# A change to a kernel

A Trainium2 kernel in raw Bass. Each change is traced through the code before it is run; then its result is given, and at the end why.

## The inputs

From the reference program:

~~~python
D_MODEL = 1024
BATCH = 1
SEQ = 512
DEPTH = 1
MEM_LEN = 256
D_MIX = D_MODEL
SSD_DIM = D_MIX // 2
SSD_HEAD_DIM = 64
SSD_HEADS = SSD_DIM // SSD_HEAD_DIM
SSD_GROUPS = 2
SSD_STATE = 64
CONV_K = 4
CHUNK = 128
SB_DIM = D_MIX - SSD_DIM
SB_HEAD_DIM = 64
SB_HEADS = SB_DIM // SB_HEAD_DIM
Q_BLOCK = 128
XA_HEADS = 4
XA_HEAD_DIM = 128
XA_DIM = XA_HEADS * XA_HEAD_DIM
D_FF = 4 * D_MODEL
EPS = 1e-5
GN = SSD_GROUPS * SSD_STATE
CONV_DIM = SSD_DIM + 2 * GN
IN_DIM = SSD_DIM + CONV_DIM + SSD_HEADS + 3 * SB_DIM
DEPTH_2 = 2
CHUNK_2 = 64
N_META = 16
N_MIXERS = 2
EPS_2 = 1e-6
GLA_HEADS = 4
GLA_KEY = D_MODEL // 2
GLA_DK = GLA_KEY // GLA_HEADS
GLA_DV = D_MODEL // GLA_HEADS
GLA_GATE_RANK = 16
GLA_TAU = 16.0
GLA_IN = 2 * GLA_KEY + 2 * D_MODEL
ATT_HEADS = 8
ATT_HEAD_DIM = D_MODEL // ATT_HEADS
KV_LATENT = 256
IDX_HEADS = 8
IDX_DIM = 64
TOPK_MAX = 256
DSA_IN = ATT_HEADS * ATT_HEAD_DIM + KV_LATENT + IDX_HEADS * IDX_DIM + IDX_DIM + IDX_HEADS
REL_BUCKETS = 32
def setup_inputs(seed=0):
    out = dict(first_inputs(seed))
    for name, value in second_inputs(seed + 1).items():
        if name != "x":
            out[name + "_2"] = value
    return out
def setup_inputs(seed=0):
    import zlib
    import numpy as np
    out = dict(_drawn_inputs(seed))
    spreads = {}
    factors = {'norm_xa_g': 8.0, 'norm_mem_g': 6.289, 'dsa_g_kv_2': 4.302}
    for name, (base, spread) in spreads.items():
        noise = np.random.default_rng([zlib.crc32(name.encode()), seed]).standard_normal(out[name].shape)
        drawn = base * np.exp(spread * noise) if base else spread * noise
        out[name] = __import__('jax').numpy.asarray(drawn.astype(out[name].dtype))
    for name, factor in factors.items():
        out[name] = (out[name] * factor).astype(out[name].dtype)
    return out
~~~

## The kernel

This version passes the check below. Parts that the changes do not touch are left out, as marked.

~~~python
from contextlib import ExitStack
import numpy as np
import concourse.bass as bass
from concourse import mybir
F32 = mybir.dt.float32
F32R = mybir.dt.float32r
ALU = mybir.AluOpType
ACT = mybir.ActivationFunctionType
AX = mybir.AxisListType
P = 128
D = 1024
KD = D // P
# ... lines 13 to 25 left out
UNIT = 2048
# ... lines 27 to 30 left out
def swiglu_layers(n, tokens):
    rows = []
    for part, tiles in zip("abc", (8, 8, 6)):
        rows += [(f"up{n}{part}", tiles, 8, 2, tokens, False), (f"dn{n}{part}", 4, tiles, 2, tokens, False)]
    return rows
LAYERS = [
# ... lines 37 to 44 left out
    *swiglu_layers(0, T2),
    ("kw", 1, 8, 1, T2, False), ("qi", 2, 8, 2, S1, False), ("c", 1, 8, 2, T2, False),
    ("aq", 4, 8, 2, S1, False), ("dk", 1, 2, 8, T2, False), ("dv", 1, 2, 5, T2, True),
    ("a_out", 4, 8, 2, S1, False),
# ... lines 49 to 55 stand in the diff
        self.name, self.units, self.kc, self.tpu, self.n, self.token_major = row
        self.unit0, self.tile0 = unit0, tile0
        self.tiles_end = tile0 + self.units * self.tpu
        self.last = row is LAYERS[-1]
        self.quads = QUADS.get(self.name, ())
        self.unrolled = self.name.startswith(("ff1", "up"))
    def tile(self, j, m, i):
        n = self.tile0 + j * self.tpu + m
        return n % 2, n // 2 + i * self.tpu, n + 2 * i * self.tpu
# ... lines 65 to 76 left out
def places(rows):
    out, at = {}, 0
    for name, n in rows:
        out[name] = (at, n)
        at += n
    return out, at
def bucket_runs():
# ... lines 84 to 91 left out
    return [(s, e, int(b[s])) for s, e in zip(cuts[:-1], cuts[1:])], len(rel)
def build(nc, weights, x_t, mem_t, meta_t, cols, consts, w_a2b, rel_t, rel_dram, w_sums, out):
# ... lines 94 to 96 left out
    with ctx:
        def sb(name, shape, dt=F32, scope=ctx):
            return scope.enter_context(nc.sbuf_tensor(name, shape, dt))
# ... lines 100 to 102 left out
        def sem(name):
            if name not in sems:
                sems[name] = ctx.enter_context(nc.semaphore(name))
            return sems[name]
        h = sb("h", [P, KD, T2])
        w_raw = sb("w_raw", [P, 2, UNIT])
# ... lines 109 to 198 left out
        k_all = sb("k_all", [P, KD, T2], scope=after_v)
        p_t = sb("p_t", [P, 2, 4, S1], scope=after_v)
        after_v.close()
# ... lines 202 to 209 stand in the diff
        vt_raw_scope.close()
        vt_lo = sb("vt_lo", [P, 4, 4, HALF], F32R, scope=quad_scope)
        quad_scope.close()
# ... lines 213 to 238 left out
        seen_bias = sb("seen_bias", [P, 2, sum(META + P * n for n in range(1, 5))], scope=phase)
# ... lines 240 to 248 left out
        def link(eng, ins):
            name = f"{eng.engine.name}_chain"
            chains[name] = chains.get(name, 0) + 1
            ins.then_inc(sem(name), 1)
            eng.wait_ge(sem(name), chains[name])
# ... lines 254 to 259 left out
        def one(t, k, a, b):
            return t[:, bass.ds(k, 1), a:b].rearrange("p a n -> p (a n)")
# ... lines 262 to 267 left out
        quad_units = [L.unit0 + u for L in layer.values() for u in L.quads]
        quad_seq = {u: q for q, u in enumerate(quad_units)}
# ... lines 270 to 277 left out
        def w_block(t, unit, a, b):
            return t[:, unit % 2, a * BLOCK_W:b * BLOCK_W]
        def quad_rows(run, t, a, b):
            units = [layer[run[0]].unit0 + u for u in run[1]]
            if t is w_sums:
                t = t[quad_seq[units[0]]:quad_seq[units[-1]] + 1]
            else:
                t = t[units[0]:units[-1] + 1:units[1] - units[0] if len(units) > 1 else 1]
            return t[:, :, a * BLOCK_W:b * BLOCK_W].rearrange("q p n -> p q n")
        def sums_made(group):
            return 16 * sum(len(SUM_RUNS[g]) for g in list(SUM_RUNS)[0:list(SUM_RUNS).index(group) + 1])
        def pool_quad_base(pool, group, *parts):
            for run in SUM_RUNS[group]:
                if run[0][3] in parts:
                    pool.dma_start(quad_rows(run, w_sums, 0, 4), quad_rows(run, weights, 0, 4))\
                        .then_inc(sem("sum_base"), 16)
        def pool_quad_pairs(pool, group):
            pool.wait_ge(sem("sum_base"), sums_made(group))
            for run in SUM_RUNS[group]:
                pool.dma_start(quad_rows(run, w_sums, 3, 4), quad_rows(run, weights, 0, 1), accum_op=ALU.add)\
                    .then_inc(sem("sum_s1"), 16)
                pool.dma_start(quad_rows(run, w_sums, 0, 1), quad_rows(run, weights, 1, 2), accum_op=ALU.add)\
                    .then_inc(sem("sum_s3"), 16)
        def pool_quad_triples(pool, group):
            pool.wait_ge(sem("sum_s1"), sums_made(group))
            for run in SUM_RUNS[group]:
                pool.dma_start(quad_rows(run, w_sums, 1, 2), quad_rows(run, w_sums, 3, 4), accum_op=ALU.add)\
                    .then_inc(sem("sum_s2"), 16)
        def pool_quad_fours(pool, group):
# ... lines 307 to 310 left out
            for run in SUM_RUNS[group]:
                pool.dma_start(quad_rows(run, w_sums, 2, 3), quad_rows(run, w_sums, 1, 2), accum_op=ALU.add)\
                    .then_inc(sem("sum_s4"), 16)
        def sp_unit(sp, unit):
            s, q = unit % 2, quad_seq.get(unit)
            if unit > 1:
                sp.wait_ge(sem("w_lo_ready"), unit - 1)
            if q is None:
                sp.dma_start(w_raw[:, s, :], weights[unit]).then_inc(sem(f"w_loaded{s}"), 16)
                return
            made = sums_made(quad_layer[unit][0:3])
            sp.dma_start(w_raw[:, s, BLOCK_W:], weights[unit][:, BLOCK_W:]).then_inc(sem(f"w_loaded{s}"), 16)
            sp.wait_ge(sem("sum_s1"), made)
            sp.dma_start(w_raw[:, s, 0:BLOCK_W], w_sums[q][:, 3 * BLOCK_W:]).then_inc(sem("quad_s1"), 16)
            if q:
                sp.wait_ge(sem("w_lo_ready"), quad_units[q - 1] + 1)
            sp.wait_ge(sem("sum_s3"), made)
            sp.wait_ge(sem("sum_s4"), made)
            sp.dma_start(w_sum[:, :], w_sums[q][:, 0:3 * BLOCK_W]).then_inc(sem("quad_sums"), 16)
        def quad_hi(act, unit, part, tiles_before):
            q = quad_seq[unit]
            if part == 0:
                act.wait_ge(sem("lin_done"), tiles_before)
                act.wait_ge(sem(f"w_loaded{unit % 2}"), 16 * (unit // 2 + 1))
                nc.scalar.activation(w_block(w_hi, unit, 1, 2), w_block(w_raw, unit, 1, 2), ACT.Copy)\
                    .then_inc(sem("quad_w_hi"), 1)
            elif part == 1:
                nc.scalar.activation(w_block(w_hi, unit, 2, 4), w_block(w_raw, unit, 2, 4), ACT.Copy)\
                    .then_inc(sem("quad_w_hi"), 1)
            elif part == 2:
                act.wait_ge(sem("quad_s1"), 16 * (q + 1))
                nc.scalar.activation(w_block(w_hi, unit, 0, 1), w_block(w_raw, unit, 0, 1), ACT.Copy)\
# ... lines 343 to 354 stand in the diff
            dve.wait_ge(sem("quad_w_hi"), 3 * q + part + 1)
            nc.vector.tensor_tensor(w_block(w_lo, unit, a, b), w_block(w_raw, unit, a, b),
                                    w_block(w_hi, unit, a, b).bitcast(F32), ALU.subtract)\
                .then_inc(sem("quad_w_lo"), 1)
        def for_units(eng, L, body, peel=False):
# ... lines 360 to 369 left out
        def split_width(unit, i):
            if isinstance(i, int):
                L = [L for L in layer.values() if L.unit0 <= unit + 2 * i][-1]
# ... lines 373 to 375 left out
        def split_hi(act, unit, i, tiles_before):
# ... lines 377 to 381 left out
            nc.scalar.activation(w_hi[:, s, 0:n], w_raw[:, s, 0:n], ACT.Copy).then_inc(sem("w_hi_ready"), 1)
        def split_lo(dve, unit, i, does):
            s = unit % 2
            dve.wait_ge(sem("w_hi_ready"), unit + 1 + 2 * i)
            n = split_width(unit, i)
            does.tensor_tensor(w_lo[:, s, 0:n], w_raw[:, s, 0:n], w_hi[:, s, 0:n].bitcast(F32),
                               ALU.subtract).then_inc(sem("w_lo_ready"), 1)
        def next_hi(act, L, j, i):
            if L.last and 2 * i + j == L.units - 1:
                return
            split_hi(act, L.unit0 + j + 1, i, L.tile(j, 0, i)[2])
        def next_lo(dve, L, j, i, does=nc.vector):
# ... lines 394 to 401 left out
        def pe_first_unit(pe, L, hi, lo, N):
            w = [t[:, 0, :].rearrange("p (k n) -> p k n", k=L.kc) for t in (w_hi, w_lo)]
            pe.wait_ge(sem("w_hi_ready"), 1)
# ... lines 405 to 418 left out
        def pe_linear(pe, L, hi, lo, first=0, ready=None, after=None, k_banks=1, between=None, first_unit=0):
            def unit(j, i):
# ... lines 421 to 424 left out
                pe.wait_ge(sem("w_lo_ready"), L.unit0 + j + 1 + 2 * i)
# ... lines 426 to 433 left out
                for m in range(L.tpu):
                    slot, before, _ = L.tile(j, m, i)
                    if not isinstance(before, int) or before:
                        pe.wait_ge(sem(f"lin_taken{slot}"), before)
# ... lines 438 to 470 left out
        def act_evacuate(act, L, tile, after=None):
            def unit(j, i):
                next_hi(act, L, j, i)
                for m in range(L.tpu):
                    do_at(after, 2 * i + j, m)
                    slot, _, n = L.tile(j, m, i)
                    act.wait_ge(sem("lin_done"), n + 1)
                    tile(j, i, m, slot).then_inc(sem(f"lin_taken{slot}"), 1)
            for_units(act, L, unit, after is not None)
        def act_splits(act, L, after=None):
# ... lines 481 to 485 left out
        def dve_splits(dve, L, does=nc.vector, after=None):
# ... lines 487 to 494 left out
        def dve_evacuate(dve, L, tile, after=None):
            def unit(j, i):
# ... lines 497 to 499 left out
                for m in range(L.tpu):
                    slot, _, n = L.tile(j, m, i)
                    dve.wait_ge(sem("lin_done"), n + 1)
                    tile(j, i, m, slot).then_inc(sem(f"lin_taken{slot}"), 1)
# ... lines 504 to 506 left out
        def dve_residual(dve, L, scale=None, N=None, after=None, scale2=None, after_first=None, splits_from=0):
            base = KD * residual_layers.index(L.name)
            def unit(j, i):
# ... lines 510 to 513 left out
                for m in range(L.tpu):
                    slot, before, n = L.tile(j, m, i)
# ... lines 516 to 518 left out
                    if scale is None:
                        nc.vector.tensor_tensor(ht, ht, psum_tile(slot, L.n), ALU.add)\
                            .then_inc(sem(f"lin_taken{slot}"), 1)
                        dve.wait_ge(sem(f"lin_taken{slot}"), before + 1)
                        nc.vector.engine_nop().then_inc(sem("h_added"), 1)
                    elif scale2 is not None:
                        halves = tmp[:, 2, 0:L.n], tmp[:, 3, 0:L.n]
                        nc.vector.tensor_tensor(halves[0], lin[slot][:, 0, 0:L.n], scale, ALU.mult)
                        nc.vector.tensor_tensor(halves[1], lin[slot][:, 1, 0:L.n], scale2, ALU.mult)\
                            .then_inc(sem(f"lin_taken{slot}"), 1)
                        dve.wait_ge(sem(f"lin_taken{slot}"), before + 1)
# ... lines 530 to 532 left out
                    else:
                        out_t = like_psum(tmp[:, 2 + par, 0:L.n], L.n)
                        nc.vector.tensor_tensor(out_t, psum_tile(slot, L.n), like_psum(scale, L.n), ALU.mult)\
                            .then_inc(sem(f"lin_taken{slot}"), 1)
                        dve.wait_ge(sem(f"lin_taken{slot}"), before + 1)
# ... lines 538 to 544 left out
        def act_residual(act, L, N, after=None, splits_from=0):
# ... lines 546 to 594 left out
        def dve_quad_operand(dve, N, j):
# ... lines 596 to 599 left out
            nc.vector.tensor_tensor(vt_lo[:, 1:4, j, 0:hf], vt_raw[:, 1:4, j, 0:hf],
                                    vt_hi[:, 1:4, j, 0:hf].bitcast(F32), ALU.subtract).then_inc(sem("quad_lo"), 1)
# ... lines 602 to 605 left out
        def act_squares(act, N, t, par):
            for q in range(len(N.slots)):
                before = t * len(N.slots) + q
                slot = q if len(N.slots) == 2 else par
                act.wait_ge(sem("square_added"), N.added0 + before - 1)
                nc.scalar.activation(tmp[:, slot, 0:N.n], N.tile(t), ACT.Square,
                                     scale=N.square_scale(t) if q else 1.0).then_inc(sem("square"), 1)
        def dve_operand(dve, N, t):
            dve.wait_ge(sem("operand_hi"), N.tiles0 + t + 1)
            nc.vector.scalar_tensor_tensor(N.lo(t), N.tile(t), N.gain(t), N.hi(t).bitcast(F32),
                                           ALU.mult, ALU.subtract).then_inc(sem("operand_lo"), 1)
        def pool_squares(pool, N, sums_before):
# ... lines 618 to 621 left out
            with pool.Fori(0, N.k * len(N.slots) // 2) as i:
                for s in range(2):
                    before = 2 * i + s
                    pool.wait_ge(sem("square_added"), N.added0 + before)
                    pool.wait_ge(sem("square"), N.squares0 + before + 1)
# ... lines 627 to 634 left out
        TOKEN_SUMS = 300
        def pe_squares(pe, N):
            pe.wait_ge(sem("square_added"), N.added0 + N.k * len(N.slots))
            for q, slot in enumerate(reversed(N.slots)):
# ... lines 639 to 646 left out
                for x, (t0, _) in enumerate(N.tokens):
                    at = (0 if N.n + N.first == T2 else 1, TOKEN_SUMS + x)
# ... lines 649 to 709 left out
            def sem(self, what):
                return sem(f"norm_{what}")
# ... lines 712 to 749 left out
        def dve_norm(dve, N):
            N.wait(dve, "root", 1)
            link(dve, nc.vector.reciprocal(rstd[:, 0:N.n], rstd[:, 0:N.n]))
            def lo(k):
                N.wait(dve, "hi", k + 1)
                nc.vector.tensor_tensor(N.lo(k), tmp[:, 2 + k % 2, 0:N.n], N.hi(k).bitcast(F32),
                                        ALU.subtract).then_inc(N.sem("ready"), 1)
            for k in range(N.k):
# ... lines 758 to 766 left out
                ins = nc.vector.scalar_tensor_tensor(t, N.tiles(k), N.gain(k), rstd[:, 0:N.n],
                                                     ALU.mult, ALU.mult)
                if N.times is not None:
                    link(dve, ins)
                    ins = nc.vector.tensor_tensor(t, t, N.times(k), ALU.mult)
# ... lines 772 to 809 left out
        Z, XBC, DT, Q, K, V = (layer[n] for n in ("z", "xbc", "dt", "q", "k", "v"))
        XK, XV, WA, WB, XQ, XO = (layer[n] for n in ("xk", "xv", "w_out_a", "w_out_b", "xq", "xo"))
        def act_projections(act):
# ... lines 813 to 819 left out
            def softplus():
                slot, before, _ = DT.tile(0, 0, 0)
                act.wait_ge(sem(f"lin_taken{slot}"), before + 1)
# ... lines 823 to 854 left out
        def dve_projections(dve):
            def scaled(t):
                return nc.vector.tensor_tensor(t, t, scale_d[:, 0:S1], ALU.mult)
            def conv(t):
                slot, before, _ = XBC.tile(t // 2 % 2, t % 2, t // 4)
                dve.wait_ge(sem(f"lin_taken{slot}"), before + 1)
# ... lines 861 to 880 left out
            slot, _, n = DT.tile(0, 0, 0)
            dve.wait_ge(sem("lin_done"), n + 1)
            nc.vector.tensor_tensor(dt_row[:, 1, :], lin[slot][0:8, 0, :], scale_d[0:8, 0:S1], ALU.mult)\
                .then_inc(sem(f"lin_taken{slot}"), 1)
# ... lines 885 to 1045 left out
        def dve_ssd_out(dve, c):
# ... lines 1047 to 1055 left out
            else:
                for g in range(2):
                    r = slice(64 * g, 64 * g + 64)
                    ins = nc.vector.tensor_tensor(
# ... lines 1060 to 1063 left out
            nc.vector.engine_nop().then_inc(sem("ssd_state"), 1)
# ... lines 1065 to 1095 left out
        def pool_sb_other(pool, hd):
            own, other, s = sb_halves(hd)
            pool.wait_ge(sem("sb_hi"), hd + 1)
            nc.gpsimd.tensor_copy(sb_k[s][other, 0, :], sb_k[s][own, 0, :]).then_inc(sem("sb_other"), 1)
# ... lines 1100 to 1104 left out
        def pool_stick_zeros(pool):
            pool.wait_ge(sem("dt_tok_ready"), 1)
            for hd in range(2):
                _, other, s = sb_halves(hd)
                nc.gpsimd.memset(sb_k[s][other, 1, :].bitcast(F32), 0.0).then_inc(sem("sb_zeros"), 1)
# ... lines 1110 to 1112 left out
        def sb_logits(pe, hd):
# ... lines 1114 to 1117 left out
            _, _, s = sb_halves(hd)
# ... lines 1119 to 1351 left out
        def pe_cross(pe):
            w_unit = XQ.unit0
            def query(t):
                unit, m = w_unit + t // 2, t % 2
                w = [x[:, unit % 2, :].rearrange("p (k n) -> p k n", k=KD) for x in (w_hi, w_lo)]
                slot, before, _ = XQ.tile(t // 2, m, 0)
                pe.wait_ge(sem("w_lo_ready"), unit + 1)
                pe.wait_ge(sem(f"lin_taken{slot}"), before)
# ... lines 1360 to 1366 left out
            def logits(hd):
                slot, before, _ = XQ.tile(hd // 2, hd % 2, 0)
                pe.wait_ge(sem(f"lin_taken{slot}"), before + 1)
# ... lines 1370 to 1392 left out
            def output(t, heads):
                unit, m = XO.unit0 + t // 4, t % 4
                w = [x[:, unit % 2, :].rearrange("p (k n) -> p k n", k=4) for x in (w_hi, w_lo)]
                slot, before, _ = XO.tile(t // 4, m, 0)
                pe.wait_ge(sem("w_lo_ready"), unit + 1)
                pe.wait_ge(sem(f"lin_taken{slot}"), before)
# ... lines 1399 to 1466 left out
        def dve_cross(dve):
            def taken(t):
                slot, _, n = XQ.tile(t // 2, t % 2, 0)
                dve.wait_ge(sem("lin_done"), n + 1)
                nc.vector.tensor_tensor(xq_t[:, t, :], lin[slot][:, 0, :], scale_d[:, 0:S1], ALU.mult)\
                    .then_inc(sem(f"lin_taken{slot}"), 1)
# ... lines 1473 to 1506 left out
            split_lo(dve, XO.unit0 + 1, 0, nc.vector)
            output_lo(2)
            output_lo(3)
        u_hi, u_lo = x_hi, x_lo
        hidden0, made = {}, 0
        for row in LAYERS:
            if row[0].startswith(("ff1", "up")):
# ... lines 1514 to 1520 left out
        def quad_done(L, t, product):
            return 6 * quad_seq[L.unit0 + t] + quad_order(L).index(product) + 1
        def pe_quad_unit(pe, L, t):
            n, hf, unit = L.n, L.n // 2, L.unit0 + t
            q, s = quad_seq[unit], unit % 2
# ... lines 1526 to 1528 left out
            for name in quad_order(L):
# ... lines 1530 to 1532 left out
                if bank is lins:
                    pe.wait_ge(sem(f"lin_taken{b // 2}"), taken[b // 2])
                elif q:
                    pe.wait_ge(sem("quad_top"), q)
# ... lines 1537 to 1543 stand in the diff
                        kk, x0 = {"p1": (k, 0), "p2": (4 + k, 0), "p3": (4 + k, hf)}[name]
                        x = [v[:, kk, x0:x0 + hf] for v in (v_hi, v_lo)]
                    else:
                        x = [v[:, ("p5", "p4", "p6", "p7").index(name), k, 0:hf] for v in (vt_hi, vt_lo)]
# ... lines 1548 to 1561 left out
        def act_quad_copy(act, L, t):
            hf = L.n // 2
            wait_product(act, L, t, "p1")
            nc.scalar.activation(tmp[:, 0, hf:2 * hf], aux[:, 0, 0:hf], ACT.Copy).then_inc(sem("quad_copy"), 1)
        def dve_quad_top(dve, L, t):
            hf = L.n // 2
            wait_product(dve, L, t, "p6")
            dve.wait_ge(sem("quad_copy"), quad_seq[L.unit0 + t] + 1)
            nc.vector.tensor_tensor(tmp[:, 0:2, 0:hf], spread_row(tmp[:, 0, hf:2 * hf]), aux[:, 1:3, 0:hf], ALU.add)\
                .then_inc(sem("quad_top"), 1)
        def dve_quad_mid(dve, L, t):
            unit, hf, n = L.unit0 + t, L.n // 2, L.n
            wait_product(dve, L, t, "p5")
            dve.wait_ge(sem("quad_top"), quad_seq[unit] + 1)
            nc.vector.tensor_tensor(tmp[:, 0:2, hf:n], spread_row(tmp[:, 0, 0:hf]), lins[:, 1:3, 0:hf], ALU.subtract)\
                .then_inc(sem("quad_mid"), 1)
        def dve_quad_second_row(dve, L, t):
            unit, hf, n = L.unit0 + t, L.n // 2, L.n
            wait_product(dve, L, t, "p4")
            dve.wait_ge(sem("quad_mid"), quad_seq[unit] + 1)
            return nc.vector.tensor_tensor(tmp[:, 2, 0:n].rearrange("p (x n) -> p x n", x=2),
                                           lins[:, 0:2, 0:hf], spread_row(tmp[:, 1, hf:n]), ALU.subtract)
        def dve_quad_first_row(dve, L, t):
            hf, n = L.n // 2, L.n
            wait_product(dve, L, t, "p3")
            dve.wait_ge(sem("quad_mid"), quad_seq[L.unit0 + t] + 1)
            return nc.vector.tensor_tensor(tmp[:, 3, hf:n], tmp[:, 0, hf:n], lins[:, 3, 0:hf], ALU.add)
        def next_quad_hi(act, L, t, *parts):
            for part in parts:
                if t + 1 in L.quads:
                    quad_hi(act, L.unit0 + t + 1, part, L.tile(t % 2, 0, t // 2)[2])
                elif part == 1:
                    next_hi(act, L, t % 2, t // 2)
        def next_quad_lo(dve, L, t, *parts):
            for part in parts:
                if t + 1 in L.quads:
                    quad_lo(dve, L.unit0 + t + 1, part)
                elif part == 1:
                    next_lo(dve, L, t % 2, t // 2)
        UP_SUMS = {0: (0,), 1: (1, 2), 2: (3,)}
        UP_PARTS = {1: (0,), 2: (1, 2)}
        def act_relu2(act, L, after=None):
            base = hidden0[L.name]
            def relu(t, m):
                slot, _, n = L.tile(t % 2, m, t // 2)
                act.wait_ge(sem("lin_done"), n + 1)
                nc.scalar.activation(tmp[:, m, 0:S1], psum_tile(slot, S1), ACT.Relu).then_inc(sem(f"lin_taken{slot}"), 1)
            def high(t, m):
                k = 2 * t + m
                act.wait_ge(sem("u_made"), base + k + 1)
# ... lines 1612 to 1620 stand in the diff
                    high(t - 1, 0)
                    next_quad_hi(act, L, t, 1)
                    high(t - 1, 1)
                else:
                    next_quad_hi(act, L, t, 1)
# ... lines 1626 to 1629 left out
                next_quad_hi(act, L, t, 2, 3)
                if after is not None and t == 0:
                    after()
                for m in range(2):
                    relu(t, m)
                    high(t, m)
            if L.name == "ff1a":
                act_quad_operand(act, l_ff, 3)
            if L.units - 1 in L.quads:
                high(L.units - 1, 0)
                high(L.units - 1, 1)
        def dve_relu2(dve, L, after=None):
            base = hidden0[L.name]
            def squared(t, m):
                slot, before, _ = L.tile(t % 2, m, t // 2)
                r = tmp[:, m, 0:S1]
                dve.wait_ge(sem(f"lin_taken{slot}"), before + 1)
                nc.vector.tensor_tensor(tmp[:, 2 + m, 0:S1], r, r, ALU.mult).then_inc(sem("u_made"), 1)
            def low(t, m):
                k = 2 * t + m
                dve.wait_ge(sem("u_hi"), base + k + 1)
                nc.vector.tensor_tensor(one(u_lo, k, 0, S1), tmp[:, 3 - m if t in L.quads else 2 + m, 0:S1],
# ... lines 1652 to 1668 stand in the diff
                elif t:
                    squared(t - 1, 1)
                next_quad_lo(dve, L, t, 0)
                if t - 1 in L.quads:
                    quad_low(t - 1)
                elif t:
                    low(t - 1, 1)
                next_quad_lo(dve, L, t, 1, 2)
                if t in L.quads:
                    dve_quad_top(dve, L, t)
                    slot, before, _ = L.tile(t % 2, 0, t // 2)
                    dve_quad_mid(dve, L, t)
                    c11 = tmp[:, 1, 0:S1 // 2]
# ... lines 1682 to 1687 stand in the diff
                    if t:
                        dve_quad_operand(dve, l_ff, t - 1)
                    dve_quad_sums(dve, l_ff, t)
# ... lines 1691 to 1694 left out
            if L.units - 1 in L.quads:
# ... lines 1696 to 1701 left out
        def dve_scale2(dve):
            link(dve, nc.vector.tensor_tensor(rstd[:, 0:S1], scale_d[:, 0:S1], scale_d[:, 0:S1], ALU.mult))
        def pe_relu2(pe, part, ready, after):
            up = layer["ff1" + part]
            pe_linear(pe, up, v_hi, v_lo, ready=ready, after=after)
            pe_linear(pe, layer["ff2" + part], u_hi, u_lo,
                      ready=lambda k: pe.wait_ge(sem("u_lo"), hidden0[up.name] + k + 1))
        A1, GQ, GK, GV, GR, GOUT = (layer[n] for n in ("a1", "gq", "gk", "gv", "gr", "g_out"))
        GCHUNK = [(0, 0, META)] + [(1 + c // 2, 64 * (c % 2), 64) for c in range(8)]
        def act_gla_projections(act):
# ... lines 1712 to 1714 left out
            for n, (t0, rows) in enumerate(TOK):
# ... lines 1716 to 1719 left out
                link(act, nc.scalar.activation(t, aux[0:rows, n % 2, :], ACT.Abs))
                link(act, nc.scalar.activation(t, t, ACT.Exp, scale=-1.0))
# ... lines 1722 to 1742 left out
        def dve_gla_projections(dve):
            def first_block_out():
                link(dve, nc.vector.reciprocal(rstd[:, META:T2], rstd[:, META:T2]))
                for t in range(KD):
                    ins = nc.vector.scalar_tensor_tensor(h[:, t, META:T2], h[:, t, META:T2], param("g_fin", t),
# ... lines 1748 to 1767 left out
        def pe_gla_projections(pe):
# ... lines 1769 to 1785 left out
            for n, (t0, rows) in enumerate(TOK):
                c0, cn = (0, 1) if n == 0 else (2 * n - 1, 2)
# ... lines 1788 to 1852 left out
        def act_gates(act):
# ... lines 1854 to 1860 left out
            def silu(t):
                slot, before, _ = GR.tile(t // 2 % 2, t % 2, t // 4)
                act.wait_ge(sem(f"lin_taken{slot}"), before + 1)
# ... lines 1864 to 1906 left out
        def dve_gates(dve):
            def state(c):
# ... lines 1909 to 1911 left out
                for e in range(4):
# ... lines 1913 to 1915 left out
                    else:
                        if e == 0:
                            dve.wait_ge(sem("gla_state"), 4 * c)
                        ins = nc.vector.scalar_tensor_tensor(
# ... lines 1920 to 1933 left out
            for t in range(KD):
# ... lines 1935 to 1942 left out
                slot, _, n = GR.tile(t // 2 % 2, t % 2, t // 4)
                dve.wait_ge(sem("lin_done"), n + 1)
                take(t // 2 % 2, t // 4, t % 2, slot).then_inc(sem(f"lin_taken{slot}"), 1)
# ... lines 1946 to 1952 left out
        def act_swiglu(act, L, after=None):
# ... lines 1954 to 1959 left out
            def high(t):
                act.wait_ge(sem("u_made"), base + t + 1)
                nc.scalar.activation(one(u_hi, t, 0, L.n), tmp[:, 2, 0:L.n], ACT.Copy).then_inc(sem("u_hi"), 1)
            for t in range(L.units):
                next_quad_hi(act, L, t, 0)
                if t - 1 in L.quads:
                    silu(t - 1)
                elif t:
                    high(t - 1)
# ... lines 1969 to 1971 left out
                if t in L.quads:
                    act_quad_copy(act, L, t)
                next_quad_hi(act, L, t, 1)
                if t - 1 in L.quads:
                    high(t - 1)
# ... lines 1977 to 1979 left out
                next_quad_hi(act, L, t, 2, 3)
                if after is not None and t == 0:
                    after()
                if t not in L.quads:
# ... lines 1984 to 1986 left out
            if L.units - 1 in L.quads:
                silu(L.units - 1)
            high(L.units - 1)
        def dve_swiglu(dve, L, after=None):
# ... lines 1991 to 1993 left out
            def gate(t):
                slot, _, n = L.tile(t % 2, 0, t // 2)
                dve.wait_ge(sem("lin_done"), n + 1)
                nc.vector.tensor_tensor(like_psum(tmp[:, 0, 0:L.n], L.n), psum_tile(slot, L.n),
                                        like_psum(scale_d[:, 0:L.n], L.n), ALU.mult)\
                    .then_inc(sem(f"lin_taken{slot}"), 1)
# ... lines 2000 to 2006 stand in the diff
                slot, _, n = L.tile(t % 2, 1, t // 2)
                dve.wait_ge(sem("gate_silu"), silu0 + t + 1)
                if t in L.quads:
                    nc.vector.tensor_tensor(u, tmp[:, 3, 0:L.n], u, ALU.mult).then_inc(sem("u_made"), 1)
                    return
                dve.wait_ge(sem("lin_done"), n + 1)
                nc.vector.tensor_tensor(like_psum(u, L.n), like_psum(tmp[:, 0, 0:L.n], L.n), psum_tile(slot, L.n),
                                        ALU.mult).then_inc(sem("u_made"), 1)
# ... lines 2015 to 2022 stand in the diff
                    quad_gate(t - 1)
                next_quad_lo(dve, L, t, 0)
                if t:
                    made(t - 1)
                if t - 1 in L.quads:
                    next_quad_lo(dve, L, t, 1)
                    low(t - 1)
                else:
                    if t:
                        low(t - 1)
                    next_quad_lo(dve, L, t, 1)
# ... lines 2034 to 2038 left out
                if t in L.quads:
                    slot, before, _ = L.tile(t % 2, 0, t // 2)
                    dve_quad_top(dve, L, t)
                    dve_quad_mid(dve, L, t)
# ... lines 2043 to 2048 stand in the diff
                elif part_a and t == 2:
                    dve_quad_operand(dve, N, 1)
                gate(t)
                next_quad_lo(dve, L, t, 2, 3)
# ... lines 2053 to 2055 left out
            if L.units - 1 in L.quads:
                quad_gate(L.units - 1)
            made(L.units - 1)
            low(L.units - 1)
        def pe_swiglu(pe, n, N):
# ... lines 2061 to 2066 stand in the diff
                pe_linear(pe, up, v_hi, v_lo, ready=(lambda k: N.wait_operand(pe, k)) if first else None,
                          after={(0, 0): lambda: pe_squares(pe, N)} if first else None)
                pe_linear(pe, layer[f"dn{n}{part}"], u_hi, u_lo, ready=u_ready)
        def act_mlp(act, n, N, next_norm):
            for part in "abc":
                act_swiglu(act, layer[f"up{n}{part}"], (lambda: act_root(act, N)) if part == "a" else None)
# ... lines 2073 to 2076 left out
        def dve_mlp(dve, n, N, next_norm):
            for part in "abc":
                up = layer[f"up{n}{part}"]
                dve_swiglu(dve, up, (lambda: dve_root(dve, N)) if part == "a" else None)
                dve_residual(dve, layer[f"dn{n}{part}"], scale=scale_d[:, 0:up.n],
                             N=next_norm if part == "c" else None)
        KW, QI, C_, AQ, DK, DV, AOUT = (layer[n] for n in ("kw", "qi", "c", "aq", "dk", "dv", "a_out"))
        TILES = (1, 2, 3, 4)
        KEYS = [META + P * n for n in range(5)]
        BLOCK = [(0, META)] + [(META + P * i, P) for i in range(4)]
# ... lines 2087 to 2129 left out
        def dve_index(dve):
# ... lines 2131 to 2136 left out
            for step, (n, hd) in enumerate(STEPS):
# ... lines 2138 to 2141 left out
                else:
                    dve.wait_ge(sem("index_added"), step)
                    ins = nc.vector.scalar_tensor_tensor(s, r, w, s, ALU.mult, ALU.add)
# ... lines 2145 to 2190 left out
        def pool_attend(pool):
# ... lines 2192 to 2197 left out
            for hd in range(HEADS):
                pool.wait_ge(sem(f"bias_loaded{hd % 2}"), 16 * (hd // 2 + 1))
                for n in TILES:
# ... lines 2201 to 2204 left out
                    at = REL0 - BLOCK[n][0]
# ... lines 2206 to 2352 left out
        def act_dsa_projections(act):
            next_hi(act, KW, 0, 0)
            act_root(act, l_mix1)
            slot, before, n = KW.tile(0, 0, 0)
# ... lines 2357 to 2359 left out
            act.wait_ge(sem(f"lin_taken{slot}"), before + 1)
            nc.scalar.activation(ki_hi[:, :], ki_t[:, :], ACT.Copy).then_inc(sem("ki_hi"), 1)
            for u in range(2):
                next_hi(act, QI, u, 0)
                for m in range(2):
                    t = 2 * u + m
                    slot, _, n = QI.tile(u, m, 0)
# ... lines 2367 to 2370 left out
        def dve_dsa_projections(dve):
            next_lo(dve, KW, 0, 0)
            dve_root(dve, l_mix1)
            slot, _, n = KW.tile(0, 0, 0)
            dve.wait_ge(sem("lin_done"), n + 1)
            dve.wait_ge(sem("wi_row"), 1)
            for r in (0, 64):
                ins = nc.vector.tensor_tensor(half(ki_t[r:r + 64, :]), lin[slot][0:64, :, 0:HALF],
                                              half(scale_d[0:64, :]), ALU.mult)
            ins.then_inc(sem(f"lin_taken{slot}"), 1)
# ... lines 2381 to 2391 left out
        def dve_latent(dve, m):
            slot, _, n = C_.tile(0, m, 0)
            dve.wait_ge(sem("lin_done"), n + 1)
            nc.vector.tensor_tensor(half(c_t[:, m, :]), psum_tile(slot, T2), half(scale_d[:, :]), ALU.mult)\
                .then_inc(sem(f"lin_taken{slot}"), 1)
# ... lines 2397 to 2451 left out
        def _(sp):
            sp.dma_start(w_raw[:, 0, :], weights[0]).then_inc(sem("w_loaded0"), 16)
            for t in range(0, KD, 2):
                sp.dma_start(h[:, t:t + 2, META:T2], x_t[:, t:t + 2, :]).then_inc(sem(f"x_loaded{t}"), 16)
            sp.dma_start(cst[:, :, :], consts).then_inc(sem("consts_loaded"), 16)
            sp.dma_start(w_raw[:, 1, :], weights[1]).then_inc(sem("w_loaded1"), 16)
            sp.dma_start(h[:, :, 0:META], meta_t).then_inc(sem("meta_loaded"), 16)
            for unit in range(2, n_units):
                sp_unit(sp, unit)
            for t in range(0, KD, 2):
                sp.wait_ge(sem("out_ready"), t + 2)
                sp.dma_start(out[:, t:t + 2, :], h[:, t:t + 2, META:T2]).then_inc(sem("out_written"), 16)
            sp.wait_ge(sem("out_written"), 16 * KD // 2)
        @block.scalar
        def _(act):
# ... lines 2467 to 2508 left out
        def _(pool):
# ... lines 2510 to 2547 left out
        def _(dve):
# ... lines 2549 to 2605 left out
        def _(pe):
# ... lines 2607 to 2644 left out
def pack_weights(a):
# ... lines 2646 to 2658 left out
    for r, part in zip(range(0, 4096, 1024), "abcd"):
# ... lines 2660 to 2667 left out
    def swiglu(n):
        up, down = a["ffn_w_in_2"][n], a["ffn_w_out_2"][n]
# ... lines 2670 to 2714 left out
def kernel(**inputs):
    import concourse.bacc as bacc
    from concourse.bass_utils import run_bass_kernel_spmd
    a = {k: np.asarray(v) for k, v in inputs.items()}
    arrays = {
        "weights": pack_weights(a),
        "x_t": feature_major(a["x"][0]), "mem_t": feature_major(a["mem"][0]),
        "meta_t": feature_major(a["meta_2"]), "cols": pack_columns(a), "consts": constants(),
        "w_a2b": np.concatenate([a["gla_w_a2_2"][0], a["gla_b_a_2"]], 0),
# ... lines 2724 to 2730 stand in the diff
    out = nc.dram_tensor("out_t", (P, KD, S1), F32, kind="ExternalOutput").ap()
    w_sums = nc.dram_tensor("weight_sums", (sum(len(at) for at in QUADS.values()), P, UNIT), F32).ap()
    build(nc, *args, rel_dram, w_sums, out)
# ... lines 2734 to 2736 left out
~~~

## The check

Each version is built for the chip and then run in the instruction-level simulator with its race detector on. The run must end, and the outputs must be finite and agree with the reference within bounds. A version can fail by a data race, a semaphore race, a deadlock, NaN or inf, wrong values, a read of memory that it has not written, or a refusal by the build. The simulator fills memory that was never written with NaN and refuses most reads of bytes that still belong to an earlier tile.

## Change 1, to the kernel above

~~~diff
--- before.py
+++ after.py
@@ -49,7 +49,8 @@
     *swiglu_layers(1, S1),
 ]
 QUADS = {"ff1b": (1, 3), "ff1c": (1, 3), "ff1d": (1, 3),
-         **{f"up{n}{part}": at for n in range(2) for part, at in zip("abc", ((3, 5, 7), (1, 3, 5, 7), (1, 3, 5)))}}
+         **{f"up{n}{part}": at for n in range(2)
+            for part, at in zip("abc", ((3, 4, 6, 7), (1, 2, 3, 5, 6, 7), (1, 2, 4, 5)))}}
 BLOCK_W = 512
 class Linear:
     def __init__(self, row, unit0, tile0):
@@ -202,8 +203,8 @@
         sb("v_place", [P, 2, KD, T2])
         quad_scope = ExitStack()
         w_sum = sb("w_sum", [P, 3 * BLOCK_W], scope=quad_scope)
-        ws_hi = sb("ws_hi", [P, 3 * BLOCK_W], F32R, scope=quad_scope)
-        ws_lo = sb("ws_lo", [P, 3 * BLOCK_W], F32R, scope=quad_scope)
+        ws_hi = sb("ws_hi", [P, 2, 3 * BLOCK_W], F32R, scope=quad_scope)
+        ws_lo = sb("ws_lo", [P, 2, 3 * BLOCK_W], F32R, scope=quad_scope)
         vt_hi = sb("vt_hi", [P, 4, 4, HALF], F32R, scope=quad_scope)
         vt_raw_scope = ExitStack()
         vt_raw = sb("vt_raw", [P, 4, 4, HALF], scope=vt_raw_scope)
@@ -343,12 +344,12 @@
                     .then_inc(sem("quad_w_hi"), 1)
             else:
                 act.wait_ge(sem("quad_sums"), 16 * (q + 1))
-                nc.scalar.activation(ws_hi[:, :], w_sum[:, :], ACT.Copy).then_inc(sem("w_hi_ready"), 1)
+                nc.scalar.activation(ws_hi[:, q % 2, :], w_sum[:, :], ACT.Copy).then_inc(sem("w_hi_ready"), 1)
         def quad_lo(dve, unit, part):
             q = quad_seq[unit]
             if part == 3:
                 dve.wait_ge(sem("w_hi_ready"), unit + 1)
-                nc.vector.tensor_tensor(ws_lo[:, :], w_sum[:, :], ws_hi[:, :].bitcast(F32), ALU.subtract)\
+                nc.vector.tensor_tensor(ws_lo[:, q % 2, :], w_sum[:, :], ws_hi[:, q % 2, :].bitcast(F32), ALU.subtract)\
                     .then_inc(sem("w_lo_ready"), 1)
                 return
             a, b = ((1, 2), (2, 4), (0, 1))[part]
@@ -1537,7 +1538,7 @@
                 for k in range(4):
                     c0 = {"p1": 512, "p2": 1024, "p4": 1536, "p5": 0, "p7": 0, "p6": 512, "p3": 1024}[name] + k * P
                     if name in ("p7", "p6", "p3"):
-                        w = [x[:, c0:c0 + P] for x in (ws_hi, ws_lo)]
+                        w = [x[:, q % 2, c0:c0 + P] for x in (ws_hi, ws_lo)]
                     else:
                         w = [x[:, s, c0:c0 + P] for x in (w_hi, w_lo)]
                     if name in ("p1", "p2", "p3"):
@@ -1612,9 +1613,17 @@
                 nc.scalar.activation(one(u_hi, k, 0, S1), tmp[:, 3 - m if t in L.quads else 2 + m, 0:S1], ACT.Copy)\
                     .then_inc(sem("u_hi"), 1)
             for t in range(L.units):
-                if t in L.quads:
+                if t in L.quads and t - 1 not in L.quads:
                     act_quad_copy(act, L, t)
                     next_quad_hi(act, L, t, 0, 1, 2, 3)
+                    continue
+                if t in L.quads:
+                    next_quad_hi(act, L, t, 0)
+                    high(t - 1, 0)
+                    act_quad_copy(act, L, t)
+                    next_quad_hi(act, L, t, 1)
+                    high(t - 1, 1)
+                    next_quad_hi(act, L, t, 2, 3)
                     continue
                 next_quad_hi(act, L, t, 0)
                 if t - 1 in L.quads:
@@ -1652,17 +1661,21 @@
                                         one(u_hi, k, 0, S1).bitcast(F32), ALU.subtract).then_inc(sem("u_lo"), 1)
             def quad_squared(t):
                 slot, before, _ = L.tile(t % 2, 0, t // 2)
+                other, other_before, _ = L.tile(t % 2, 1, t // 2)
                 for m in range(2):
-                    if m == 1:
-                        dve_quad_second_row(dve, L, t).then_inc(sem("quad_last"), 1)
-                        dve.wait_ge(sem("quad_last"), quad_seq[L.unit0 + t] + 1)
+                    if m == 1 and t + 1 in L.quads:
+                        dve_quad_second_row(dve, L, t).then_inc(sem(f"lin_taken{other}"), 1)
+                        dve.wait_ge(sem(f"lin_taken{other}"), other_before + 1)
+                    elif m == 1:
+                        link(dve, dve_quad_second_row(dve, L, t))
                     r = tmp[:, 2, 0:S1] if m else tmp[:, 3, S1 // 2:S1]
                     nc.vector.scalar_tensor_tensor(r, r, 0.0, r, ALU.max, ALU.mult).then_inc(sem("u_made"), 1)
             def quad_low(t):
                 for m in range(2):
                     low(t, m)
                 dve.wait_ge(sem("u_lo"), base + 2 * t + 2)
-                nc.vector.engine_nop().then_inc(sem(f"lin_taken{L.tile(t % 2, 1, t // 2)[0]}"), 1)
+                if t + 1 not in L.quads:
+                    nc.vector.engine_nop().then_inc(sem(f"lin_taken{L.tile(t % 2, 1, t // 2)[0]}"), 1)
             for t in range(L.units):
                 if t - 1 in L.quads:
                     quad_squared(t - 1)
@@ -1682,6 +1695,7 @@
                     nc.vector.scalar_tensor_tensor(tmp[:, 3, 0:S1 // 2], c11, 0.0, c11, ALU.max, ALU.mult)
                     dve_quad_first_row(dve, L, t).then_inc(sem(f"lin_taken{slot}"), 1)
                     dve.wait_ge(sem(f"lin_taken{slot}"), before + 1)
+                    next_quad_lo(dve, L, t, 3)
                     continue
                 next_quad_lo(dve, L, t, 3)
                 if L.name == "ff1a":
@@ -2000,7 +2014,12 @@
                 dve.wait_ge(sem(f"lin_taken{slot}"), L.tile(t % 2, 0, t // 2)[1] + 1)
                 nc.vector.engine_nop().then_inc(sem("gate_made"), 1)
             def quad_gate(t):
-                link(dve, dve_quad_first_row(dve, L, t))
+                slot, before, _ = L.tile(t % 2, 1, t // 2)
+                if t + 1 in L.quads:
+                    dve_quad_first_row(dve, L, t).then_inc(sem(f"lin_taken{slot}"), 1)
+                    dve.wait_ge(sem(f"lin_taken{slot}"), before + 1)
+                else:
+                    link(dve, dve_quad_first_row(dve, L, t))
                 nc.vector.tensor_tensor(tmp[:, 3, hf:L.n], tmp[:, 3, hf:L.n], scale_d[:, hf:L.n], ALU.mult)\
                     .then_inc(sem("gate_made"), 1)
             def made(t):
@@ -2015,8 +2034,12 @@
             def low(t):
                 slot, before, _ = L.tile(t % 2, 1, t // 2)
                 dve.wait_ge(sem("u_hi"), base + t + 1)
-                nc.vector.tensor_tensor(one(u_lo, t, 0, L.n), u, one(u_hi, t, 0, L.n).bitcast(F32), ALU.subtract)\
-                    .then_inc(sem(f"lin_taken{slot}"), 1)
+                made_lo = nc.vector.tensor_tensor(one(u_lo, t, 0, L.n), u, one(u_hi, t, 0, L.n).bitcast(F32),
+                                                  ALU.subtract)
+                if t in L.quads and t + 1 in L.quads:
+                    link(dve, made_lo)
+                    return
+                made_lo.then_inc(sem(f"lin_taken{slot}"), 1)
                 dve.wait_ge(sem(f"lin_taken{slot}"), before + 1)
             for t in range(L.units):
                 if t - 1 in L.quads:
@@ -2043,6 +2066,7 @@
                     nc.vector.tensor_tensor(tmp[:, 3, 0:hf], tmp[:, 1, 0:hf], scale_d[:, 0:hf], ALU.mult)
                     dve_quad_second_row(dve, L, t).then_inc(sem(f"lin_taken{slot}"), 1)
                     dve.wait_ge(sem(f"lin_taken{slot}"), before + 1)
+                    next_quad_lo(dve, L, t, 2, 3)
                     continue
                 if part_a and t == 1:
                     dve_quad_operand(dve, N, 0)
@@ -2061,6 +2085,7 @@
             for part in "abc":
                 up = layer[f"up{n}{part}"]
                 def u_ready(k, up=up):
+                    k = k + 1 if k in up.quads and k + 1 in up.quads else k
                     slot, before, _ = up.tile(k % 2, 1, k // 2)
                     pe.wait_ge(sem(f"lin_taken{slot}"), before + 1)
                 first = part == "a"
@@ -2724,7 +2749,7 @@
         "rel_t": a["rel_bias_2"].T,
     }
     arrays = {k: np.ascontiguousarray(v) for k, v in arrays.items()}
-    nc = bacc.Bacc("TRN2", target_bir_lowering=False, num_devices=1)
+    nc = bacc.Bacc("TRN2", target_bir_lowering=False, num_devices=1, dynamic_dma_scratch_size=4096)
     args = [nc.dram_tensor(f"in_{k}", v.shape, mybir.dt.from_np(v.dtype), kind="ExternalInput").ap()
             for k, v in arrays.items()]
     rel_dram = nc.dram_tensor("rel_by_distance", (8, P, T2 + P - 1), F32).ap()
~~~

### Trace

**Step 1. Hunks, in order.**
- `QUADS`: up a becomes (3,4,6,7), b (1,2,3,5,6,7), c (1,2,4,5). It touches `quad_seq`, `quad_units`, the `w_sums` shape and `SUM_RUNS`.
- `ws_hi`/`ws_lo`: a second half each, indexed `q % 2`.
- `quad_hi`, `quad_lo` part 3: write half `q % 2`.
- `pe_quad_unit`: p7, p6, p3 read half `q % 2`.
- `act_relu2`: a branch for adjacent quads.
- `quad_squared`, `quad_low`: `quad_last` replaced by `lin_taken{other}` or `link`.
- `dve_relu2`: part 3 before `continue`.
- `quad_gate`, `low` in `dve_swiglu`: the second slot's release moves when the next unit is a quad.
- `dve_swiglu`: parts 2 and 3 before `continue`.
- `u_ready`: a wait shifted by one unit.
- `Bacc`: `dynamic_dma_scratch_size=4096`.

**Step 2. Run shapes.** `quad_rows` takes `units[0]:units[-1]+1:units[1]-units[0]`. Would (3,4,6,7) be sliced as 3..7 step 1, five rows, against four rows of `w_sums`? It would if one run held all four. `SUM_RUNS` is built in left-out lines. The printed lines show a list of runs per group, each carrying its own units beside the layer name, and an `if len(units) > 1 else 1` case that no old layer needs (the shortest old tuple has two). With runs cut at step changes, (3,4) and (6,7) give 2 rows against 2, and (1,2,3), (5,6,7) give 3 against 3; `sums_made` counts runs, so it follows. The deciding line is not printed; this stays a residual build risk.

**Step 3. Space.** Old `ws_hi` is 1536*4 = 6144 bytes per partition, new 12288. Two buffers add 12288. The Trainium skill's SBUF page gives 16 KiB per partition for DMA-descriptor scratch; 16384 - 4096 = 12288. The growth equals what is freed, so a fit before remains a fit.

Can the smaller scratch hold the Pool descriptors? A base DMA over 3 units has 3*128 = 384 runs of 8 KiB. Over 16 queues that is 24 per side at one descriptor per run, small beside 4096 bytes on each of 16 partitions. The Trainium skill does warn that too many descriptors for the carveout hang. How the builder divides the scratch is unseen, so some risk remains.

**Step 4. Reuse of `ws_hi`, `ws_lo`.** Take up b, t = 2: part 3 prepares unit 3, with q one above unit 2's and two above unit 1's. PE may still read unit 2 from the other half. The half being written was last read by unit 1. Act's part 0 in the same iteration waited `lin_done` for `L.tile(t % 2, 0, t // 2)[2]`, all tiles through unit 1. In general quad q-2 lies at or before t-1. DVE writes `ws_lo` only after `w_hi_ready >= unit + 1`, raised behind that wait. `w_sum` has one copy, and SP waits `w_lo_ready >= quad_units[q-1]+1` before refilling it. This closes.

**Step 5. SP order.** For unit 3, SP's wait on unit 2's `ws_lo` needs DVE to run part 3 at t = 1. Does DVE leave the quad branch before it? The new `next_quad_lo(dve, L, t, 2, 3)` stands before `continue`. Act runs `next_quad_hi(act, L, t, 2, 3)` in every iteration of `act_swiglu`. Counts agree: three `quad_w_hi` per quad plus one `w_hi_ready`.

**Step 6. Deadlock in up b, t = 2, units 1 and 2 quads.**
- DVE: `quad_gate(1)`, part 0 for unit 3, `made(1)`, part 1, `low(1)`, then top and mid of unit 2.
- Act: part 0, `silu(1)`, copy of p1 for unit 2, part 1, `high(1)`, parts 2 and 3.

`quad_gate(1)` needs only products of unit 1, and `silu(1)` needs its `gate_made`. The copy needs p1 of unit 2, whose weights DVE finished at t = 1; its `aux` bank needs `quad_top >= q`, given at t = 1. DVE's part 1 waits for Act's part 1, behind the copy, so no cycle there. Unit 2's `lins` banks need both slots of unit 1: one is released by second row at t = 1, the other by `quad_gate(1)`, first on DVE at t = 2. Had that release stayed in `low(1)`, it would sit behind part 1; it has moved ahead. No cycle.

**Step 7. Is the early release safe for PSUM?** Mid reads `lins[:, 1:3]`, second row `lins[:, 0:2]`, first row `lins[:, 3]`. PE's `b // 2` makes slot 0 banks 0-1 and slot 1 banks 2-3. Second row is the last reader of banks 0-1 and releases tile m=0; first row is the last reader of bank 3, with mid already past bank 2, and releases tile m=1. This needs an even `tile0` for up layers. Between up0 and up1 lie 8+1+4+2+8+8+5+8 = 44 tiles, so the two share parity. The absolute parity rests on left-out rows, but the old second-row release of tile m=0 ahead of the bank 3 read needs the same mapping. The new release adds no requirement.

**Step 8. `lin_taken` counts.** Tile m=1 of quad t gets one increment: from first row if t+1 is a quad, otherwise from `low(t)`. For up b: units 1, 2, 5, 6 from `quad_gate`, 3 and 7 from `low`. After the loop `quad_gate(7)` uses `link` and `low(7)` releases. One per unit, all on DVE, each followed by its own wait at `before + 1`.

**Step 9. `u_ready`.** `lin_taken` for unit 1 no longer proves `u_lo` tile 1. With k = 1 the wait moves to unit 2, raised by `quad_gate(2)` at t = 3, after the linked `low(1)` at t = 2. For k = 2 it is unit 3's, raised by `low(3)`. For a, k = 3 uses `low(4)` and k = 6 uses `low(7)`; for c, k = 1 uses `low(2)`, k = 4 uses `low(5)`. `low` itself waited `u_hi`, so `u_hi` is covered too.

**Step 10. `tmp` overlaps.** Copy(2) writes `tmp[:, 0, hf:n]`, last read by first row of unit 1. Act reaches it after `silu(1)`, which follows `gate_made`, behind first row. Second row of unit 2 writes `tmp[:, 2]`; its readers `high(1)` and `low(1)` are done, since `low(1)` waits `u_hi` and is linked. `tmp[:, 3, 0:hf]` is rewritten after `made(1)`, proven complete by `u_made` then `u_hi`. Top's write of `tmp[:, 1, 0:hf]` follows its last reader through DVE waits.

**Step 11. relu2.** The ff1 tuples remain (1,3), so the adjacent branches never run. `quad_last` becomes a `link`, still an increment and wait on the preceding instruction before `tmp[:, 2]` is read. No other printed line waits on `quad_last`. Part 3 does nothing when t+1 is not a quad.

**Step 12. First quads in a.** The first quad is still unit 3, so operands made at t = 1 and 2 keep their deadline. PE's new slices are [P, 128] F32R, the shape used before.

**Step 13. Weighing.** No ordering fault appears. Open are the run cutting in `SUM_RUNS` (build) and the smaller descriptor scratch. The riskiest new access is the next quad's writes into banks 2-3, closed by `dve_quad_first_row(dve, L, t).then_inc(sem(f"lin_taken{slot}"), 1)`; the matching `u_lo` reads are closed by the `k + 1` in `u_ready`. The forecast is a pass.

Verdict before the run: it passes the check (chance of passing: 77 in 100).

### Result

The version failed with a semaphore race.

~~~text
SemaphoreRace: Activation (I-1846) waits for semaphore $110 quad_s1 >= 112, which can be met by SP (I-246) (incremented it to 112) and also by SP (I-254) (incremented it to 128): on hardware the wait may pass after either.
~~~

## Trying a fix

Activation's wait for `quad_s1` >= 112 is `16 * (q + 1)` in `quad_hi` part 2 with q = 6: ff1b, ff1c and ff1d hold q 0 to 5, so q = 6 is unit 3 of up0a. SP's I-246 brings 112; I-254, for q = 7, brings 128. The new `QUADS` makes q = 7 unit 4. For it `sp_unit` has waited only `w_lo_ready >= unit - 1`, which covers unit 2, and the wait on `quad_units[q - 1] + 1` comes after the `quad_s1` DMA. Both DMAs can be in flight, mixing their partial increments. With a gap of two units the first wait covered the previous quad. Each increment must follow the earlier ones or Activation's wait. An SP wait on `quad_s1` itself supplies the former for every pair, without holding the load until `ws_lo` is made; `quad_sums` is already guarded.

~~~diff
--- before.py
+++ after.py
@@ -323,4 +323,6 @@
             sp.dma_start(w_raw[:, s, BLOCK_W:], weights[unit][:, BLOCK_W:]).then_inc(sem(f"w_loaded{s}"), 16)
             sp.wait_ge(sem("sum_s1"), made)
+            if q:
+                sp.wait_ge(sem("quad_s1"), 16 * q)
             sp.dma_start(w_raw[:, s, 0:BLOCK_W], w_sums[q][:, 3 * BLOCK_W:]).then_inc(sem("quad_s1"), 16)
             if q:
~~~

Before issuing quad q, SP sees all 16 * q increments of `quad_s1`, so the increment to 128 is ordered after the one to 112 and cannot satisfy the earlier count. The wait depends only on SP's own previous DMAs, already issued, so it adds no cycle; counts and space stay unchanged. The other adjacent-quad semaphores hold on the printed lines. Left-out product waits or the smaller descriptor scratch could still hide a second fault. Chance of passing: 82 in 100.

The patched version passed the check.

The pass confirms that ordering each `quad_s1` copy behind the previous one closes the race; the patched version was not run on a chip. It cures the fault. "cannot satisfy the earlier count" is false: 128 meets `>= 112`, harmlessly once 112 has landed. That ff1 takes q 0 to 5 rests on left-out `LAYERS` rows, though the message's values fit it.

## Why change 1 failed

The rule comes from the message and from the Trainium skill's DMA page: two DMAs in flight on one semaphore can fill a count before the first has landed. Before the change, the SP wait on the split two units back covered the previous quad, because ACT raises `w_hi_ready` for a quad only after its part 2. A chip could thus read stale bytes of `w_raw` block 0 (not run).

The trace in hindsight. Step 5 was too narrow. Its counts are right, but it followed "SP order" only for deadlock and closed with "Counts agree: three `quad_w_hi` per quad plus one `w_hi_ready`", never counting `quad_s1`. Step 4 checked the single `w_sum` and its `quad_units[q-1]+1` wait, which also protects `quad_sums`. It did not ask what separates two `quad_s1` copies.

Setting `sp.wait_ge(sem("w_lo_ready"), unit - 1)` beside the new pair (3, 4) shows a reach of two units against a spacing of one. Step 12, on the first quads in part a, looked only at operand deadlines and the shape of PE's slices. Step 13's "No ordering fault appears" was therefore false, and its "riskiest new access" was not the one that failed.

The risks left open in steps 2 and 3, run cutting and descriptor scratch, did not stop the patched version, which keeps both. For the scratch that settles nothing about a chip.

To carry over. When a change makes special units adjacent, recheck every DMA semaphore counted once per such unit. Find the wait on the issuing engine that proves the previous DMA has landed or was consumed, and compare its reach in units with the new spacing.
